# A change to a kernel

A Trainium2 kernel in raw Bass. Each change is traced through the code before it is run; then its result is given, and at the end why.

## The inputs

From the reference program:

~~~python
D_MODEL = 1024
BATCH = 1
SEQ = 512
DEPTH = 1
D_INNER = 2 * D_MODEL
SSD_HEAD_DIM = 64
SSD_HEADS = D_INNER // SSD_HEAD_DIM
SSD_GROUPS = 4
SSD_HEADS_PER_GROUP = SSD_HEADS // SSD_GROUPS
SSD_STATE = 128
CONV_WIDTH = 4
CHUNK = 128
XBC_WIDTH = D_INNER + 2 * SSD_GROUPS * SSD_STATE
DT_MIN = 0.001
DT_MAX = 0.1
POOL_WINDOWS = (2, 4, 8, 16)
POOL_GROUPS = len(POOL_WINDOWS)
POOL_WIDTH = D_MODEL
POOL_GROUP_WIDTH = POOL_WIDTH // POOL_GROUPS
N_BRANCHES = 2
D_FF = 4 * D_MODEL
N_MOD = 6
NORM_EPS = 1e-5
IN_SPLITS = (D_INNER,
             D_INNER + XBC_WIDTH,
             D_INNER + XBC_WIDTH + SSD_HEADS,
             D_INNER + XBC_WIDTH + SSD_HEADS + POOL_WIDTH)
IN_COLS = IN_SPLITS[-1] + N_BRANCHES * D_MODEL
ML_H = 4
ML_HD = D_MODEL // 8
ML_W = ML_H * ML_HD
ML_CONV = 4
ML_CHUNK = 64
ATT_H = 8
ATT_KV = 2
ATT_HD = 64
ATT_W = ATT_H * ATT_HD
WINDOW = 128
ATT_BLOCK = WINDOW
ROPE_THETA = 10000.0
MIX_W = ML_W + ATT_W
D_FF_2 = 2816
FFN_CONV = 3
def setup_inputs(seed=0):
    out = dict(first_inputs(seed))
    for name, value in second_inputs(seed + 1).items():
        if name != "x":
            out[name + "_2"] = value
    return out
def setup_inputs(seed=0):
    import zlib
    import numpy as np
    out = dict(_drawn_inputs(seed))
    spreads = {}
    factors = {'b_ada': 2.996,
     'conv_b': 8.0,
     'd_skip': 3.982,
     'ssd_norm_w': 3.702,
     'pre_mix_g_2': 4.133,
     'ml_conv_b_2': 64.0,
     'ml_i_b_2': 200.0,
     'ml_norm_g_2': 7.549,
     'attn_sinks_2': 4.611,
     'attn_norm_g_2': 4.135,
     'post_mix_g_2': 3.939,
     'pre_ffn_g_2': 2.952,
     'ffn_conv_b_2': 7.444,
     'post_ffn_g_2': 3.82}
    for name, (base, spread) in spreads.items():
        noise = np.random.default_rng([zlib.crc32(name.encode()), seed]).standard_normal(out[name].shape)
        drawn = base * np.exp(spread * noise) if base else spread * noise
        out[name] = __import__('jax').numpy.asarray(drawn.astype(out[name].dtype))
    for name, factor in factors.items():
        out[name] = (out[name] * factor).astype(out[name].dtype)
    return out
~~~

## The kernel

This version passes the check below. Parts that the changes do not touch are left out, as marked.

~~~python
from contextlib import ExitStack
import numpy as np
import concourse.bass as bass
from concourse import mybir
F32 = mybir.dt.float32
F32R = mybir.dt.float32r
ALU = mybir.AluOpType
ACT = mybir.ActivationFunctionType
AX_X = mybir.AxisListType.X
P = 128
D_MODEL = 1024
SEQ = 512
KD = D_MODEL // P
TC = SEQ // P
D_INNER = 2 * D_MODEL
# ... lines 16 to 21 left out
CONV_W = 4
# ... lines 23 to 28 left out
GATE0 = U0 + D_MODEL
D_FF = 4 * D_MODEL
FF_HALF = D_FF // P // 2
MH = 4
# ... lines 33 to 35 left out
AD = 64
# ... lines 37 to 50 left out
ADA_COLS = D_MODEL
class Unit:
    def __init__(self, name, weight, k0, kn, segs, act, ak0=0, token_major=False, first=True, last=True, tag=None,
                 halves=False):
        self.name, self.weight, self.k0, self.kn, self.segs = name, weight, k0, kn, segs
        self.act, self.ak0, self.token_major, self.first, self.last = act, ak0, token_major, first, last
        self.cols = sum(w + pad for _, w, pad in segs)
        self.tag = tag
        self.n_tiles = TC if token_major else (8 if act == "pool" else -(-self.cols // P))
        self.halves = halves
        self.n_jobs = 2 * self.n_tiles if halves else self.n_tiles
        assert kn * self.cols <= SLOT
def plan_units():
    u = [Unit("DT", "w_in", 0, KD, [(DT0, HEADS, 0)], "h")]
    def branch(g):
        return [Unit(f"Y{i}", "w_branch_ssd", 4 * g, 4, [(512 * i, 512, 0)], "yT", tag=(g, i)) for i in range(2)]
    for g in range(GROUPS):
        x0 = XBC0 + GW * g
        u += [Unit(f"X{i}", "w_in", 0, KD, [(x0 + 256 * i, 256, 0)], "h", tag=(g, i)) for i in range(2)]
        u += [Unit("BC", "w_in", 0, KD, [(B0 + STATE * g, STATE, 0), (C0 + STATE * g, STATE, 0)], "h", tag=(g, 0))]
        u += [Unit(f"Z{i}", "w_in", 4 * i, 4, [(GW * g, GW, 0)], "h", ak0=4 * i, token_major=True,
                   first=(i == 0), last=(i == 1), tag=(g, i)) for i in range(2)]
        if g:
            u += branch(g - 1)
    u += [Unit("U", "w_in", 0, KD, [(U0 + 256 * i, 256, 0)], "h", tag=i) for i in (2, 3, 0, 1)]
    u += branch(GROUPS - 1)
    u += [Unit("GS", "w_in", 0, KD, [(GATE0 + 256 * i, 256, 0)], "h", tag=i) for i in range(4)]
    u += [Unit("PW", "pool_w", 0, KD, [(0, 256, 0)], "pool")]
    u += [Unit("GP", "w_in", 0, KD, [(GATE0 + D_MODEL + 256 * i, 256, 0)], "h", tag=i) for i in range(4)]
# ... lines 80 to 87 stand in the diff
    u += [Unit("KV", "w_in_2", 0, KD, [(KV2, 256, 0)], "h", token_major=True)]
    u += [Unit(f"QA{i}", "w_in_2", 4 * i, 4, [(QA2, 512, 0)], "h", ak0=4 * i, token_major=True,
               first=(i == 0), last=(i == 1)) for i in range(2)]
    u += [Unit("GA", "w_in_2", 0, KD, [(GATES2, MH, 32 - MH), (GATES2 + MH, MH, 0)], "h")]
    u += [Unit("QK", "w_in_2", 0, KD, [(256 * i, 256, 0)], "h", tag=i) for i in range(4)]
    u += [Unit(f"V{i}", "w_in_2", 4 * i, 4, [(2 * MW, MW, 0)], "h", ak0=4 * i, token_major=True,
               first=(i == 0), last=(i == 1)) for i in range(2)]
    u += [Unit(f"O{i}", "w_in_2", 4 * i, 4, [(3 * MW, MW, 0)], "h", ak0=4 * i, token_major=True,
               first=(i == 0), last=(i == 1)) for i in range(2)]
    u += [Unit("WO", "w_out_2", 0, KD, [(256 * i, 256, 0)], "h", tag=i) for i in range(4)]
    for half in range(2):
        u += [Unit("FU", "w_up_2", 0, KD, [(P * (G2_HALF * half + i), P, 0), (D_FF_2 + P * (G2_HALF * half + i), P, 0)],
                   "h", tag=(half, i)) for i in range(G2_HALF)]
        u += [Unit("FD", "w_down_2", G2_HALF * half + 6 * j, (6, G2_HALF - 6)[j], [(256 * i, 256, 0)], "hidden2",
                   ak0=6 * j, first=(j == 0), last=(j == 1), tag=(half, i)) for i in range(4) for j in range(2)]
# ... lines 103 to 119 left out
    at, out = 0, {}
# ... lines 121 to 126 left out
def constants():
    out = np.zeros((P, N_CONST), np.float32)
    def put(name, value):
        at, n = CONST_AT[name]
# ... lines 131 to 138 left out
    half = AD // 2
    inv = np.float32(10000.0) ** (-np.arange(half, dtype=np.float32) / np.float32(half))
    ang = np.arange(SEQ, dtype=np.float32)[:, None] * inv.astype(np.float32)[None, :]
    put("cos", np.cos(ang).reshape(TC, P, half).transpose(1, 0, 2))
    put("sin", np.sin(ang).reshape(TC, P, half).transpose(1, 0, 2))
# ... lines 144 to 149 left out
def ada_slots(at):
    both = (0, 1)
    up0, dn0 = at["UP"][0], at["DN"][0]
    up1, dn1, fu0 = at["UP"][8], at["DN"][8], at["FU"][0]
# ... lines 154 to 166 left out
def plan_steps(units):
    before, mid, end = ({u.n: [] for u in units} for _ in range(3))
    at = {}
    for u in units:
        at.setdefault(u.name, []).append(u.n)
    def find(name, g=0):
        return at[name][g]
    def slot(s):
        return (mid, end)[s % 2][s // 2]
    def square_sums(norm, units_of):
        for pair, n in enumerate(units_of[:-1]):
            mid[n + 1].append(("sumsq", (norm, pair)))
        return [("sumsq", (norm, KD // 2 - 1))]
    def all_sums(norm):
        return [("sumsq", (norm, pair)) for pair in range(KD // 2)]
    before[0] += all_sums(0) + [("norm", 0)]
    mid[find("X0")] += [("dt_turn", 0), ("dt_gates", 0)]
    mid[find("X1")] += [("dt_sums", 0)]
    end[find("X1")] += [("seg_rows", 0)]
    mid[find("BC")] += [("seg_fill", 0)]
    for g in range(GROUPS):
        for t in range(4):
            slot(2 * find("X1", g) + t).append(("xs_turn", (g, t)))
        end[find("BC", g)] += [("silu", g)]
        mid[find("Z0", g)] += [("b_turn", g)]
    for g in range(GROUPS):
        scan = 2 * find("Z0", g) + 1
        turns = 2 * (find("X0", g + 1) if g + 1 < GROUPS else at["U"][0])
        for i in range(TC):
            slot(scan + i).append(("ssd_scores", (g, i)))
            slot(scan + i + 1).append(("ssd_out", (g, i)))
            slot(scan + i + 2).append(("ssd_norm", (g, i)))
            slot(max(scan + i + 3, turns + i)).append(("ssd_turn", (g, i)))
    for n, t in enumerate(WINDOW_ORDER):
# ... lines 201 to 208 stand in the diff
    end[at["QK"][0]] += [("rope_q", 2), ("rope_q", 3), ("ml_exp", 0)]
    mid[at["QK"][1]] += [("ml_columns", 0)]
    for hd in range(MH):
        slot(2 * at["QK"][3] + hd).append(("k_turn", hd))
    first = 2 * at["QK"][1]
    for q in range(2 * TC):
        slot(first + q).append(("att_scores", q))
        slot(first + q + 1).append(("att_exp", q))
        slot(first + q + 2).append(("att_turn", q))
        slot(first + q + 3).append(("att_out", q))
    for i in range(TC):
        slot(first + 2 * i + 5).append(("att_square", i))
        slot(first + 2 * i + 6).append(("att_norm", i))
        slot(first + 10 + i).append(("att_join", i))
    for c in range(TC):
        slot(2 * at["V1"][0] + c).append(("ml_scores", c))
        slot(2 * at["V1"][0] + c + 1).append(("ml_out", c))
    end[at["O1"][0]] += [("heads", 0)]
    before[at["WO"][0]] += [("att_hi", 0)] + [("join", c) for c in range(TC)] + [("join_last", 0)]
    wo = at["WO"][0]
    mid[wo] += all_sums(3)[:-1]
    mid[wo + 1] += [all_sums(3)[-1], ("norm", 3)]
    mid[wo + 2] += [("sumsq", (4, 0)), ("sumsq", (4, 1))]
    mid[wo + 3] += [("sumsq", (4, 2))]
    before[at["FU"][0]] += [("sumsq", (4, 3)), ("norm", 4)] + all_sums(5) + [("norm", 5)]
    last = square_sums(6, at["FD"][9::2]) + [("norm", 6)]
    ada_due = (at["UP"][0], at["FU"][0])
    for p, n in enumerate(ada_slots(at)):
        mid[n].append(("ada_piece", p))
        if p + 2 < 80:
            end[n].append(("ada_load", p + 2))
        if p % 8 == 7:
            (end[n] if n + 1 in ada_due else mid[n + 1]).append(("ada_sum", p // 8 + 2))
    rank = ["silu", "b_turn", "ssd_out", "ssd_scores", "xs_turn", "ssd_turn", "rope_q", "ml_columns", "att_turn", "att_out",
            "att_scores", "k_turn", "att_join", "ml_out", "ml_scores"]
    for steps in (*mid.values(), *end.values()):
        by_rank(steps, rank)
    end[at["OUT"][3]].append(("cross", 1))
    end[at["DN"][15]].append(("cross", 2))
    order = [s for u in units for s in before[u.n] + mid[u.n] + end[u.n]] + last
    return before, mid, end, last, order
BANKS_OF = {"ada_sum": "B", "dt_turn": "A", "dt_sums": "A", "seg_rows": "A", "b_turn": "A", "ssd_scores": "ABC",
            "ssd_out": "DBC", "ssd_turn": "A", "rope_k": "A", "rope_q": "A", "ml_columns": "AD", "k_turn": "A",
            "att_scores": "BC", "att_turn": "BC", "att_out": "D", "ml_scores": "BC", "ml_out": "DBACAC",
# ... lines 253 to 256 left out
def build(nc, stream, w_ada, w_ada2, x_in, params_in, consts_in, out):
    units = plan_units()
    before, mid, end, last, order = plan_steps(units)
    bank_use, used = {}, {b: 0 for b in "ABCD"}
    for stage in before[0][:4] + [("ada_sum", 1), ("ada_sum", 0)] + [s for s in order if s not in before[0][:4]]:
# ... lines 262 to 265 left out
        elif name == "sumsq":
            banks = "D" if item == sum_stage(item[0]) else ""
# ... lines 268 to 271 left out
        for b in banks:
            bank_use[stage].append((b, used[b]))
# ... lines 274 to 277 left out
    for u in units:
        unit_at.setdefault(u.name, []).append(u.n)
    with ExitStack() as ctx:
        def alloc(stack, name, shape, dt=F32):
            return stack.enter_context(nc.sbuf_tensor(name, [P] + list(shape), dt))
        x = alloc(ctx, "x", [KD, SEQ])
        h_hi, h_lo = (alloc(ctx, f"h_{s}", [KD, SEQ], F32R) for s in ("hi", "lo"))
# ... lines 285 to 290 left out
        half = alloc(ctx, "half", [24 * CONV_W + 24 + 8 * CONV_W + 8 + MH])
# ... lines 292 to 297 left out
        tmp = alloc(ctx, "tmp", [4, SEQ])
# ... lines 299 to 349 left out
        with ExitStack() as s7:
            s7.enter_context(nc.sbuf_tensor("skip7", [P, 2 * G2_HALF * SEQ + SEQ], F32))
            ysum = alloc(s7, "ysum", [KD, SEQ])
        main = [ctx.enter_context(nc.psum_tensor(f"main{i}", [P, SEQ], F32)) for i in range(4)]
        aux = {b: ctx.enter_context(nc.psum_tensor(f"aux{b}", [P, SEQ], F32)) for b in "ABCD"}
        def sem(name):
            return ctx.enter_context(nc.semaphore(name))
# ... lines 357 to 359 left out
        aux_free = {b: sem(f"aux_free{b}") for b in "ABCD"}
# ... lines 361 to 363 left out
        (par_in, x_in_sem, hi_done, lo_done, unit_done, dve_chain, act_chain, pool_chain, ada_used, conv_a,
         conv_d, conv_t, conv_s, turned, x_ready, ysum_ready, norm_sq, norm_use, norm_add, norm_rt, norm_tmp,
         norm_hi, norm_lo, cs_t, dt_f, dt_x, dt_e, dt_s, dt_acs, dt_last, seg_e, mix, pre_x, y_ready,
# ... lines 367 to 372 left out
         add_half, rt_half, root_half, tmp_half, hi_half, lo_half, id_half, lo_pool) = [
            sem(n) for n in (
                "par_in x_in_sem hi_done lo_done unit_done dve_chain act_chain pool_chain ada_used conv_a conv_d "
                "conv_t conv_s turned x_ready ysum_ready norm_sq norm_use norm_add norm_rt norm_tmp norm_hi norm_lo "
# ... lines 377 to 382 left out
                "x_half sq_half add_half rt_half root_half tmp_half hi_half lo_half id_half lo_pool "
# ... lines 384 to 398 left out
        cw_half = half[:, 0:96]
        cb_half = half[:, 96:120]
        mw_half = half[:, 120:152]
        mb_half = half[:, 152:160]
        mn_half = half[:, 160:164]
# ... lines 404 to 420 left out
        acts = {"h": (h_hi, h_lo), "yT": (yt_hi, yt_lo), "pool": (p_hi, p_lo), "pv": (v_hi, v_lo),
                "mixed": (p_hi, p_lo), "hidden": (f_hi, f_lo), "hidden2": (g_hi, g_lo)}
        NORMS = [("x", 0, 0, "h"), ("x", 1, 3, "h"), ("x", 2, 6, "h"), ("x", None, None, "x"),
                 ("ysum", 3, None, "add"), ("x", 4, 9, "h"), ("ysum", 5, None, "add")]
        eps_both, weight_both, nothing = small[:, 20:21], small[:, 24:32], small[:, 36:52]
        NORM_EPS_OF = [pc("eps1"), pc("eps1"), eps_both, pc("eps1"), pc("eps2"), pc("eps2"), pc("eps2")]
        X_AT = [0, 8, 24, 24, None, 40, None]
        Y_AT = {4: 8, 6: 24}
        split_norms = [n for n, v in enumerate(NORMS) if v[3] == "h"]
        crossing = {unit_at["OUT"][3]: 1, unit_at["DN"][15]: 2}
        half_cols = (slice(0, SEQ // 2), slice(SEQ // 2, SEQ))
        root, r_col = small[:, 52:56], small[:, 56:60]
# ... lines 433 to 438 stand in the diff
            return (lo_pool if k % 2 else lo_half), KD // 2 * (i - 1) + k // 2 + 1
        def crossed(sem_a, sem_b, i, h, k):
            return (sem_a, KD * (i - 1) + k + 1) if h == 0 else (sem_b, KD * i + k + 1)
        turn_of = {}
        for g in range(GROUPS):
            for t in range(4):
# ... lines 445 to 455 left out
        row_i, row_f, row_m, row_b = (flat_k[0:MH, SEQ * n:SEQ * (n + 1)] for n in range(4))
        row_e, row_t, row_z = (flat_v[0:MH, SEQ * n:SEQ * (n + 1)] for n in range(3))
        @block.sync
        def _(sp):
            def load_unit(u):
# ... lines 461 to 463 left out
                k = u.kn * u.cols
# ... lines 465 to 477 left out
            for u in units:
                if u.name == "OUT" and u.tag == 2:
# ... lines 480 to 488 left out
        def _(pool):
            chain = [0]
            def link(ins):
                chain[0] += 1
                ins.then_inc(pool_chain, 1)
                pool.wait_ge(pool_chain, chain[0])
            def split_lo(u):
                s = u.n % 2
                k = u.kn * u.cols
# ... lines 498 to 548 left out
            def att_hi(i, n):
                for c in range(TC):
                    pool.wait_ge(ja_hi, c + 1)
                    nc.gpsimd.tensor_tensor(h_lo[:, 4:8, chunk(c)], att_t[c], h_hi[:, 4:8, chunk(c)],
# ... lines 553 to 559 left out
                for name, item in steps:
                    n = count.get(name, 0)
                    count[name] = n + 1
                    if name in stages:
                        stages[name](item, n)
            def odd_lows(i):
# ... lines 566 to 572 stand in the diff
            for u in units:
                run(before[u.n])
                if u.n - 1 in crossing:
                    odd_lows(crossing[u.n - 1])
                if u.n + 1 < len(units):
                    split_lo(units[u.n + 1])
                run(sorted(mid[u.n], key=xdt_first))
                run(sorted(end[u.n], key=xdt_first))
        @block.tensor
        def _(pe):
            def take(stage, k):
                b, use = bank_use[stage][k]
                if use:
                    pe.wait_ge(aux_free[b], use)
                return aux[b], aux_full[b]
            def operands_ready(u):
                if u.act == "h":
                    n = sum(1 for v in split_norms if first_unit_after[v] <= u.n)
                    if u.name != "WO" and u.n not in first_unit_after.values():
                        pe.wait_ge(norm_hi, KD * n)
                        pe.wait_ge(norm_lo, KD * n)
# ... lines 594 to 598 left out
            def project(u, part, between=None):
# ... lines 600 to 603 left out
                wh = w_hi[:, s, 0:u.kn * u.cols].rearrange("p (k c) -> p k c", k=u.kn)
                wl = w_lo[:, s, 0:u.kn * u.cols].rearrange("p (k c) -> p k c", k=u.kn)
# ... lines 606 to 610 left out
                for t in jobs:
# ... lines 612 to 622 left out
                    for k in ks:
                        if t == 0 and u.n in (0, unit_at["FU"][0]):
                            m = sum(1 for v in split_norms if first_unit_after[v] < u.n)
                            pe.wait_ge(norm_hi, KD * m + k + 1)
                            pe.wait_ge(norm_lo, KD * m + k + 1)
# ... lines 628 to 635 left out
                        for a, w in ((ah, wh), (al, wh), (ah, wl)):
# ... lines 637 to 639 left out
                            if u.halves:
                                ins = nc.tensor.matmul(bank[:, 0:SEQ // 2], w[:, k, chunk(t % 2)], a[:, ka_, half_cols[t // 2]],
                                                       start=start, stop=stop)
                            elif u.token_major:
                                ins = nc.tensor.matmul(bank[:, 0:u.cols], a[:, ka_, chunk(t)], w[:, k, :], start=start, stop=stop)
                            else:
                                col = P * (t % 2) if u.act == "pool" else P * t
                                n = min(P, u.cols)
# ... lines 648 to 653 left out
            def column_sums(i, h):
# ... lines 655 to 659 left out
                for c in (2 * h, 2 * h + 1):
                    ins = nc.tensor.matmul(bank[:, c:c + 1], rstd[:, chunk(c)], ones[:, 0:1], start=True, stop=True)
                ins.then_inc(full, 1)
            def spread(i, h):
                bank, full = take(("cross", i), 2 * h + 1)
                pe.wait_ge(root_half, 2 * (i - 1) + h + 1)
                for c in (2 * h, 2 * h + 1):
                    ins = nc.tensor.matmul(bank[:, chunk(c)], r_col[:, c:c + 1].to_broadcast([P, P]), ident, start=True, stop=True)
                ins.then_inc(full, 1)
            def behind_norm(u, i, h, at_k):
                s = u.n % 2
                if h == 0:
# ... lines 672 to 678 stand in the diff
                    for a, w in ((h_hi, wh), (h_hi, wl), (h_lo, wh)):
                        if a is h_lo:
                            pe.wait_ge(*low_made(i, h, k))
# ... lines 682 to 696 stand in the diff
            def cross(u, v, i):
                project(u, 0)
                run(mid[u.n])
                run(end[u.n])
                project(u, 1, ((2, 3), {(2, 6): lambda: column_sums(i, 0), (3, 2): lambda: spread(i, 0)}))
                behind_norm(v, i, 0, {2: lambda: column_sums(i, 1), 5: lambda: spread(i, 1)})
                behind_norm(v, i, 1, {})
            def sumsq(item, n):
                i, pair = item
                if item == sum_stage(i):
                    bank, full = take(("sumsq", item), 0)
# ... lines 708 to 712 left out
                for k in range(2 * pair, 2 * pair + 2):
                    pe.wait_ge(norm_sq, KD * i + k + 1)
                    ins = nc.tensor.matmul(aux["D"][:, :], ones, tmp[:, k % 2, :], start=(k == 0), stop=(k == KD - 1))
                    ins.then_inc(norm_use if k < KD - 1 else aux_full["D"], 1)
            def ada_sum(s, n):
# ... lines 718 to 720 left out
                for t in range(KD):
                    ins = nc.tensor.matmul(bank[:, t:t + 1], acc[:, chunk(t)], ones[:, 0:1], start=True, stop=True)
                ins.then_inc(full, 1)
            def dt_turn(i, n):
                bank, full = take(("dt_turn", 0), 0)
                pe.wait_ge(dt_f, 1)
                for c in range(TC):
                    ins = nc.tensor.transpose(bank[:, HEADS * c:HEADS * (c + 1)], sq_out[0:HEADS, chunk(c)], ident[0:HEADS, 0:HEADS])
# ... lines 729 to 737 left out
            def seg_rows_(i, n):
                bank, full = take(("seg_rows", 0), 0)
                pe.wait_ge(seg_src, 1)
                for c in range(TC):
                    ins = nc.tensor.transpose(bank[:, chunk(c)], seg_left[:, c, :], ident)
                ins.then_inc(full, 1)
            def xs_turn(i, n):
# ... lines 745 to 748 left out
                for c in range(TC):
                    ins = nc.tensor.transpose(bank[:, chunk(c)], tmp[:, cn % 2, chunk(c)], ident)
                ins.then_inc(full, 1)
            def b_turn(g, n):
# ... lines 753 to 755 left out
                for c in range(TC):
                    ins = nc.tensor.transpose(bank[:, chunk(c)], bc[:, g % 2, 0, chunk(c)], ident)
                ins.then_inc(full, 1)
            def ssd_scores(i, n):
# ... lines 760 to 762 left out
                nc.tensor.matmul(bank[:, 0:P], bc[:, g % 2, 0, chunk(c)], bc[:, g % 2, 1, chunk(c)],
# ... lines 764 to 773 left out
            def ssd_out(i, n):
# ... lines 775 to 777 left out
                if c:
                    pe.wait_ge(st_ready, n)
                    nc.tensor.matmul(bank[:, :], bc[:, g % 2, 1, chunk(c)], state[:, :], start=True, stop=True).then_inc(full, 1)
# ... lines 781 to 950 left out
        def _(act):
            chain = [0]
            def link(ins):
                chain[0] += 1
                ins.then_inc(act_chain, 1)
                act.wait_ge(act_chain, chain[0])
            run_act = nc.scalar.activation
            def full(stage, k):
                b, use = bank_use[stage][k]
                act.wait_ge(aux_full[b], use + 1)
                return aux[b], aux_free[b]
# ... lines 962 to 964 left out
            def tile(j):
                act.wait_ge(main_full[j % 4], j // 4 + 1)
                return main[j % 4], main_free[j % 4]
            def split_hi(u):
                s = u.n % 2
                k = u.kn * u.cols
# ... lines 971 to 974 left out
            def convolve(u, t):
# ... lines 976 to 982 left out
                run_act(tmp[:, cn % 2, :], bank[:, :], ACT.Identity, bias=b, scale=w[:, 3:4]).then_inc(conv_a, 1)
                open_tanh.append(cn)
# ... lines 985 to 992 left out
            def evict(u, t):
# ... lines 994 to 996 left out
                elif u.name == "Z1":
# ... lines 998 to 1001 left out
                    run_act(z[:, t, :], bank[:, :], ACT.Tanh, scale=0.5).then_inc(z_t, 1)
# ... lines 1003 to 1007 left out
                elif u.name == "GS":
# ... lines 1009 to 1012 left out
                    link(run_act(tmp[:, k % 2, :], bank[:, :], ACT.Tanh, scale=0.5))
                    act.sem_inc(gate_t, 1)
                elif u.name == "PW":
                    bank, free = tile(j)
                    run_act(v_hi[:, t, :], bank[:, :], ACT.Copy, scale=pc("pool_scale", t, t + 1)).then_inc(pv_hi, 1)
                elif u.name == "GP":
# ... lines 1019 to 1021 left out
                    run_act(xs_tok[:, k // 4, k % 4, :], bank[:, :], ACT.Tanh, scale=0.5).then_inc(free, 1)
                elif u.name == "BP":
                    k = 2 * u.tag + t
                    act.wait_ge(mx_t, k + 1)
                    if k == 0:
                        act.wait_ge(*units_over(unit_at["PW"][0] + 1))
                    run_act(p_hi[:, k, :], x[:, k, :], ACT.Copy).then_inc(mx_hi, 1)
                elif u.name == "UP":
                    half_, i = u.tag
                    n = FF_HALF * half_ + 2 * i + t
# ... lines 1032 to 1046 stand in the diff
                elif u.name == "KV":
                    bank, free = tile(j)
                    run_act(va[:, t, :], bank[:, P:2 * P], ACT.Copy).then_inc(kv_ready, 1)
                elif u.name == "V1":
                    bank, free = tile(j)
                    act.wait_ge(col_ready, 1)
                    link(run_act(v1[:, t, :, 0:MD], bank[:, :].rearrange("p (h d) -> p h d", h=MH), ACT.Copy))
                    act.sem_inc(free, 1)
                    act.sem_inc(v_ready, 1)
                elif u.name == "O1":
# ... lines 1057 to 1059 left out
                    link(run_act(og[:, t, :], bank[:, :], ACT.Tanh, scale=0.5))
# ... lines 1061 to 1068 left out
                elif u.name == "FU":
# ... lines 1070 to 1075 left out
                    run_act(tmp[:, t, :], bank[:, :], ACT.Identity, bias=pc("ff_conv_b", col, col + 1),
                            scale=pc("ff_conv_w", 3 * col + 2, 3 * col + 3)).then_inc(gel_a, 1)
# ... lines 1078 to 1098 left out
            def sumsq(item, n):
                i, pair = item
# ... lines 1101 to 1105 left out
                for k in range(2 * pair, 2 * pair + 2):
# ... lines 1107 to 1119 left out
                    run_act(to, a[:, k, :], ACT.Square,
                            scale=weight_both[:, k:k + 1] if i == 2 else 1.0).then_inc(norm_sq, 1)
            def norm(i, n):
                kind = NORMS[i][3]
                bank, free = full(("sumsq", sum_stage(i)), 0)
                if i == 0:
                    act.wait_ge(both_in, 1)
                    run_act(weight_both, weight_both, ACT.Sqrt, bias=pc("eps2"))
                run_act(rstd[:, :], bank[:, :], ACT.Sqrt, bias=NORM_EPS_OF[i], scale=1.0 / D_MODEL).then_inc(norm_rt, 1)
                if kind == "h":
                    m = split_norms.index(i)
                    shift = mod_at(NORMS[i][2])
                    if i:
                        act.wait_ge(*units_over(first_unit_after[i]))
                    for k in range(KD):
                        act.wait_ge(norm_tmp, KD * m + k + 1)
                        run_act(h_hi[:, k, :], tmp[:, 2 + k % 2, :], ACT.Identity, bias=shift[:, k:k + 1]).then_inc(norm_hi, 1)
            def cross(u, v, i):
                def square(k, h):
                    if h == 0:
                        act.wait_ge(x_half, 2 * (i - 1) + k - KD + 3)
                        act.wait_ge(norm_add, (KD - 1) * SPREAD.index(i) + k - 2)
                    else:
                        act.wait_ge(x_ready, X_AT[i] - KD + k + 1)
                    cols = half_cols[h]
                    run_act(tmp[:, k % 2, cols], x[:, k, cols], ACT.Square,
                            scale=weight_both[:, k:k + 1] if i == 2 else 1.0).then_inc(norm_sq if h else sq_half, 1)
# ... lines 1147 to 1161 stand in the diff
                run_act(small[:, 21:22], ones[:, 0:1], ACT.Sqrt)
                square(KD - 2, 0)
                square(KD - 1, 0)
                root_of(0)
                j = u.job0 + 1
                act.wait_ge(main_full[j % 4], j // 4 + 1)
# ... lines 1168 to 1177 left out
            def dt_gates(i, n):
# ... lines 1179 to 1181 left out
                link(run_act(edec[:, :, :], edec[:, :, :], ACT.Exp, scale=-1.0))
                run_act(edec[:, :, :], edec[:, :, :], ACT.Ln, bias=ones[:, 0:1]).then_inc(dt_e, 1)
# ... lines 1184 to 1196 left out
            def select(n):
                g, c = n // TC, n % TC
                run_act(seg_lhs[:, n % 2, :], seg_left[:, c, :], ACT.Copy, scale=cc("group_of", g, g + 1)).then_inc(seg_l, 1)
# ... lines 1200 to 1233 left out
            def ssd_norm(i, n):
                g, c = i
                act.wait_ge(y_rs, n + 1)
                run_act(z[:, c, :], z[:, c, :], ACT.Copy, scale=ss[:, 2:3]).then_inc(y_norm, 1)
            def ssd_turn(i, n):
# ... lines 1239 to 1242 left out
                run_act(yt_hi[:, :, chunk(c)], y_turned[:, :, :], ACT.Copy).then_inc(yt_h, 1)
# ... lines 1244 to 1278 left out
            def ml_gates(i, n):
# ... lines 1280 to 1282 left out
                run_act(row_e, row_e, ACT.Ln, bias=ones[0:MH, 0:1]).then_inc(mg_e, 1)
            def ml_exp(i, n):
# ... lines 1285 to 1288 left out
                run_act(quant[96:96 + MH, :], row_m, ACT.Exp, scale=-1.0).then_inc(mg_s, 1)
# ... lines 1290 to 1299 left out
            def att_hi(i, n):
                act.wait_ge(*units_over(unit_at["WO"][0]))
                for c in range(TC):
                    act.wait_ge(ja_t, c + 1)
                    run_act(h_hi[:, 4:8, chunk(c)], att_t[c], ACT.Copy).then_inc(ja_hi, 1)
            def join(c, n):
                act.wait_ge(jn_t, c + 1)
                run_act(h_hi[:, 0:4, chunk(c)], tmp[:, c, :].rearrange("p (t d) -> p t d", t=4), ACT.Copy).then_inc(jn_hi, 1)
# ... lines 1308 to 1322 left out
            run_act(cst[:, :, :].rearrange("p a k -> p (a k)"), par[:, 0:2 * KD],
                    ACT.Tanh, scale=0.5).then_inc(cs_t, 1)
# ... lines 1325 to 1350 left out
        def _(dve):
            chain = [0]
            def link(ins):
                chain[0] += 1
                ins.then_inc(dve_chain, 1)
                dve.wait_ge(dve_chain, chain[0])
            stt, tt, ts = nc.vector.scalar_tensor_tensor, nc.vector.tensor_tensor, nc.vector.tensor_scalar
# ... lines 1358 to 1361 left out
            def tile(j):
                dve.wait_ge(main_full[j % 4], j // 4 + 1)
                return main[j % 4], main_free[j % 4]
# ... lines 1365 to 1380 left out
            def finish_silu():
# ... lines 1382 to 1396 left out
                stt(dst, tmp[:, 2 + cn % 2, :], 1.0, acc, ALU.add, ALU.mult).then_inc(conv_s, 1)
# ... lines 1398 to 1541 left out
            def ada_sum(s, n):
# ... lines 1543 to 1546 left out
                if s in (1, 4, 7, 10):
                    link(stt(mul[:, MULS[s][0], :], mod_at(s), 1.0, pc(MULS[s][1]), ALU.add, ALU.mult))
# ... lines 1549 to 1555 left out
            def sumsq(item, n):
                i, pair = item
                if i in SPREAD:
                    for k in range(max(1, 2 * pair), 2 * pair + 2):
# ... lines 1560 to 1562 left out
            def reciprocal_root(i):
                dve.wait_ge(norm_rt, i - 1 if i > 2 else 1)
                link(nc.vector.reciprocal(rstd[:, :], rstd[:, :]))
                dve.sem_inc(aux_free["D"], 1)
            def norm(i, n):
                src, m_, _, kind = NORMS[i]
                a = x if src == "x" else ysum
                scale = pc("norm_final") if m_ is None else mul[:, m_, :]
                if i:
                    reciprocal_root(i)
                if kind == "x":
                    for k in range(KD):
                        stt(x[:, k, :], x[:, k, :], scale[:, k:k + 1], rstd[:, :], ALU.mult, ALU.mult).then_inc(x_ready, 1)
                elif kind == "add":
                    for k in range(KD):
                        link(stt(ysum[:, k, :], ysum[:, k, :], scale[:, k:k + 1], rstd[:, :], ALU.mult, ALU.mult))
                        tt(x[:, k, :], x[:, k, :], ysum[:, k, :], ALU.add).then_inc(x_ready, 1)
                else:
                    m = split_norms.index(i)
                    shift = mod_at(NORMS[i][2])
                    if i:
                        dve.wait_ge(*units_over(first_unit_after[i]))
                    for k in range(KD + 1):
                        if k < KD:
                            if k >= 2:
                                dve.wait_ge(norm_lo, KD * m + k - 1)
                            stt(tmp[:, 2 + k % 2, :], x[:, k, :], scale[:, k:k + 1], rstd[:, :], ALU.mult,
                                ALU.mult).then_inc(norm_tmp, 1)
                        if k:
                            dve.wait_ge(norm_hi, KD * m + k)
                            dve.wait_ge(norm_tmp, KD * m + k)
                            stt(h_lo[:, k - 1, :], tmp[:, 2 + (k - 1) % 2, :], shift[:, k - 1:k], h_hi[:, k - 1, :],
                                ALU.add, ALU.subtract).then_inc(norm_lo, 1)
            def cross(u, v, i):
                m = split_norms.index(i)
                gate = mul[:, 6, :] if u.name == "OUT" else mod_at(5)
                scale, shift = mul[:, NORMS[i][1], :], mod_at(NORMS[i][2])
                spread = [None, None]
                def evict_half(k, h):
                    j = u.job0 + 2 * h + k - (KD - 2)
                    bank, free = tile(j)
                    cols = half_cols[h]
                    link(stt(x[:, k, cols], bank[:, 0:SEQ // 2], gate[:, k:k + 1], x[:, k, cols], ALU.mult, ALU.add))
                    dve.sem_inc(free, 1)
                    dve.sem_inc(x_ready if h else x_half, 1)
                def add_square(k, h):
# ... lines 1609 to 1612 left out
                    cols = half_cols[h]
                    link(tt(rstd[:, cols], rstd[:, cols], tmp[:, k % 2, cols], ALU.add))
                    dve.sem_inc(norm_add if h else add_half, 1)
                def invert(h):
                    c = slice(2 * h, 2 * h + 2)
                    dve.wait_ge(rt_half, 2 * (i - 1) + h + 1)
                    nc.vector.reciprocal(r_col[:, c], root[:, c]).then_inc(root_half, 1)
                def product(k, h):
# ... lines 1621 to 1633 stand in the diff
                    if h == 0 and k % 2:
                        return
# ... lines 1636 to 1642 stand in the diff
                    dve.wait_ge(x_back, 16)
                evict_half(KD - 2, 0)
                add_square(KD - 2, 0)
                evict_half(KD - 1, 0)
                add_square(KD - 1, 0)
# ... lines 1648 to 1671 stand in the diff
                dve.sem_inc(free, 1)
                dve.sem_inc(dt_x, 1)
            def dt_gates(i, n):
                dve.wait_ge(dt_e, 1)
                link(stt(dt[:, :, :], dt[:, :, :], 0.0, edec[:, :, :], ALU.max, ALU.add))
                stt(dta[:, :, :], dt[:, :, :], -1.0, each(cdec[:, 0, :], TC), ALU.mult, ALU.mult).then_inc(dt_s, 1)
# ... lines 1678 to 1903 left out
            def gate_heads(c):
                dve.wait_ge(og_t, c + 1)
                stt(hm[:, c, :], og[:, c, :], 1.0, hm[:, c, :], ALU.add, ALU.mult).then_inc(ml_out, 1)
# ... lines 1907 to 1988 left out
        at = 0
# ... lines 1990 to 2000 left out
        at, n = PARAM_AT[name]
# ... lines 2002 to 2014 left out
    at, _ = PARAM_AT["gate_b"]
# ... lines 2016 to 2039 left out
~~~

## The check

Each version is built for the chip and then run in the instruction-level simulator with its race detector on. The run must end, and the outputs must be finite and agree with the reference within bounds. A version can fail by a data race, a semaphore race, a deadlock, NaN or inf, wrong values, a read of memory that it has not written, or a refusal by the build. The simulator fills memory that was never written with NaN and refuses most reads of bytes that still belong to an earlier tile.

## Change 1, to the kernel above

~~~diff
--- before.py
+++ after.py
@@ -80,8 +80,7 @@
     u += [Unit("BP", "w_branch_pool", 0, KD, [(256 * i, 256, 0)], "pv", tag=i) for i in range(4)]
     u += [Unit("OUT", "w_out", 0, KD, [(256 * i, 256, 0)], "mixed", tag=i, halves=(i == 3)) for i in range(4)]
     for half in range(2):
-        u += [Unit("UP", "w_up", 0, KD, [(256 * (8 * half + i), 256, 0)], "h", tag=(half, i),
-                   halves=(half == 0 and i == 0)) for i in range(8)]
+        u += [Unit("UP", "w_up", 0, KD, [(256 * (8 * half + i), 256, 0)], "h", tag=(half, i)) for i in range(8)]
         u += [Unit("DN", "w_down", FF_HALF * half + 8 * j, 8, [(256 * i, 256, 0)], "hidden", ak0=8 * j,
                    first=(j == 0), last=(j == 1), tag=(half, i), halves=(half == 1 and i == 3))
               for i in range(4) for j in range(2)]
@@ -201,8 +200,8 @@
         slot(2 * at["U"][0] + 3 + n).append(("window", t))
     slot(2 * at["U"][0] + 3 + KD).append(("window_last", 0))
     for pair in range(3):
-        end[at["OUT"][pair]].append(("sumsq", (1, pair)))
-        end[at["DN"][9 + 2 * pair]].append(("sumsq", (2, pair)))
+        (mid[at["OUT"][pair + 1]] if pair < 2 else end[at["OUT"][2]]).append(("sumsq", (1, pair)))
+        (mid[at["DN"][10 + 2 * pair]] if pair < 2 else end[at["DN"][13]]).append(("sumsq", (2, pair)))
     mid[at["QA0"][0]] += [("rope_k", 0)]
     end[at["GA"][0]] += [("rope_q", 0), ("rope_q", 1), ("ml_gates", 0)]
     mid[at["QK"][0]] += [("ml_scan", 0)]
@@ -433,6 +432,8 @@
         first_unit_after = {0: 0, 1: unit_at["UP"][0], 2: unit_at["KV"][0], 5: unit_at["FU"][0]}
         def chunk(c):
             return slice(P * c, P * (c + 1))
+        def sweep_slot(h, k):
+            return aux["CDA"[k % 3]][:, 0:SEQ // 2] if h else tmp[:, 2 + k % 2, half_cols[(k // 2) % 2]]
         def low_made(i, h, k):
             if h:
                 return norm_lo, KD * i + k + 1
@@ -566,7 +567,7 @@
                 cols = half_cols[0]
                 for k in range(1, KD, 2):
                     pool.wait_ge(id_half, KD // 2 * (i - 1) + k // 2 + 1)
-                    nc.gpsimd.tensor_tensor(h_lo[:, k, cols], tmp[:, 2 + k % 2, cols], h_hi[:, k, cols],
+                    nc.gpsimd.tensor_tensor(h_lo[:, k, cols], sweep_slot(0, k), h_hi[:, k, cols],
                                             ALU.subtract).then_inc(lo_pool, 1)
             link(nc.gpsimd.memset(small[:, 60:64], -0.5))
             split_lo(units[0])
@@ -672,7 +673,8 @@
                     pe.wait_ge(lo_done, u.n + 1)
                 wh = w_hi[:, s, 0:u.kn * u.cols].rearrange("p (k c) -> p k c", k=u.kn)
                 wl = w_lo[:, s, 0:u.kn * u.cols].rearrange("p (k c) -> p k c", k=u.kn)
-                for t in (2 * h, 2 * h + 1):
+                tiles = (2 * h, 2 * h + 1) if u.token_major else (0, 1)
+                for t in tiles:
                     j = u.job0 + t
                     pe.wait_ge(main_free[j % 4], j // 4)
                 for k in range(KD):
@@ -682,15 +684,15 @@
                         elif w is wh:
                             pe.wait_ge(*crossed(hi_half, norm_hi, i, h, k))
                         start, stop = k == 0 and a is h_hi and w is wh, k == KD - 1 and a is h_lo
-                        for t in (2 * h, 2 * h + 1):
+                        for t in tiles:
                             j = u.job0 + t
                             bank = main[j % 4]
                             if u.token_major:
                                 ins = nc.tensor.matmul(bank[:, 0:u.cols], a[:, k, chunk(t)], w[:, k, :], start=start, stop=stop)
                             else:
-                                ins = nc.tensor.matmul(bank[:, 0:SEQ // 2], w[:, k, chunk(t % 2)], a[:, k, half_cols[h]],
+                                ins = nc.tensor.matmul(bank[:, half_cols[h]], w[:, k, chunk(t)], a[:, k, half_cols[h]],
                                                        start=start, stop=stop)
-                            if stop:
+                            if stop and (h or u.token_major):
                                 ins.then_inc(main_full[j % 4], 1)
                     if k in at_k:
                         at_k[k]()
@@ -1032,15 +1034,9 @@
                     k = 2 * i + t
                     if n >= 2:
                         act.wait_ge(hid_t, n - 1)
-                    if u.halves:
-                        for h in range(2):
-                            bank, free = tile(j + 2 * h)
-                            link(run_act(tmp[:, n % 2, half_cols[h]], bank[:, 0:SEQ // 2], ACT.Relu))
-                            act.sem_inc(free, 1)
-                    else:
-                        bank, free = tile(j)
-                        link(run_act(tmp[:, n % 2, :], bank[:, :], ACT.Relu))
-                        act.sem_inc(free, 1)
+                    bank, free = tile(j)
+                    link(run_act(tmp[:, n % 2, :], bank[:, :], ACT.Relu))
+                    act.sem_inc(free, 1)
                     if half_ and k == 0:
                         act.wait_ge(*units_over(unit_at["DN"][7] + 1))
                     run_act(f_hi[:, k, :], tmp[:, n % 2, :], ACT.Square).then_inc(hid_hi, 1)
@@ -1147,15 +1143,13 @@
                 def root_of(h):
                     bank, free = full(("cross", i), 2 * h)
                     c = slice(2 * h, 2 * h + 2)
-                    link(run_act(root[:, c], bank[:, c], ACT.Sqrt, bias=NORM_EPS_OF[i], scale=1.0 / D_MODEL))
-                    act.sem_inc(free, 1)
-                    act.sem_inc(rt_half, 1)
+                    run_act(root[:, c], bank[:, c], ACT.Sqrt, bias=NORM_EPS_OF[i], scale=1.0 / D_MODEL).then_inc(rt_half, 1)
                 def high(k, h):
                     act.wait_ge(*crossed(tmp_half, norm_tmp, i, h, k))
-                    run_act(h_hi[:, k, half_cols[h]], tmp[:, 2 + k % 2, half_cols[h]], ACT.Identity,
+                    run_act(h_hi[:, k, half_cols[h]], sweep_slot(h, k), ACT.Identity,
                             bias=mod_at(NORMS[i][2])[:, k:k + 1]).then_inc(hi_half if h == 0 else norm_hi, 1)
                     if h == 0 and k % 2:
-                        run_act(tmp[:, 2 + k % 2, half_cols[h]], tmp[:, 2 + k % 2, half_cols[h]], ACT.Identity,
+                        run_act(sweep_slot(h, k), sweep_slot(h, k), ACT.Identity,
                                 bias=mod_at(NORMS[i][2])[:, k:k + 1]).then_inc(id_half, 1)
                 run(mid[u.n])
                 run(end[u.n])
@@ -1621,13 +1615,14 @@
                     cols = half_cols[h]
                     if k == 0:
                         spread[h] = full(("cross", i), 2 * h + 1)
-                    if k >= 2:
-                        dve.wait_ge(*low_made(i, h, k - 2))
-                    ins = stt(tmp[:, 2 + k % 2, cols], x[:, k, cols], scale[:, k:k + 1], spread[h][0][:, cols], ALU.mult, ALU.mult)
-                    if k == KD - 1:
+                    lag = 3 if h else 4
+                    if k >= lag:
+                        dve.wait_ge(*low_made(i, h, k - lag))
+                    ins = stt(sweep_slot(h, k), x[:, k, cols], scale[:, k:k + 1], spread[h][0][:, cols], ALU.mult, ALU.mult)
+                    if k == KD - 1 and h:
                         link(ins)
                         dve.sem_inc(spread[h][1], 1)
-                        dve.sem_inc(norm_tmp if h else tmp_half, 1)
+                        dve.sem_inc(norm_tmp, 1)
                     else:
                         ins.then_inc(norm_tmp if h else tmp_half, 1)
                 def low(k, h):
@@ -1636,7 +1631,7 @@
                     cols = half_cols[h]
                     dve.wait_ge(*crossed(hi_half, norm_hi, i, h, k))
                     dve.wait_ge(*crossed(tmp_half, norm_tmp, i, h, k))
-                    stt(h_lo[:, k, cols], tmp[:, 2 + k % 2, cols], shift[:, k:k + 1], h_hi[:, k, cols], ALU.add,
+                    stt(h_lo[:, k, cols], sweep_slot(h, k), shift[:, k:k + 1], h_hi[:, k, cols], ALU.add,
                         ALU.subtract).then_inc(lo_half if h == 0 else norm_lo, 1)
                 run(mid[u.n])
                 if u.name == "OUT":
@@ -1648,24 +1643,27 @@
                 run(end[u.n])
                 invert(0)
                 evict_half(KD - 2, 1)
-                for k in range(KD):
-                    product(k, 0)
+                for k in range(KD + 1):
+                    if k < KD:
+                        product(k, 0)
                     if k == 4:
                         add_square(KD - 1, 1)
-                    if k:
-                        low(k - 1, 0)
+                    if k >= 2:
+                        low(k - 2, 0)
                     if k == 2:
                         add_square(KD - 2, 1)
                         evict_half(KD - 1, 1)
-                    if k == 6:
+                    if k == 7:
                         invert(1)
-                low(KD - 1, 0)
                 dve.wait_ge(*units_over(v.n))
-                for k in range(KD):
-                    product(k, 1)
-                    if k:
-                        low(k - 1, 1)
-                low(KD - 1, 1)
+                for k in range(KD + 2):
+                    if k < KD:
+                        product(k, 1)
+                    if k >= 2:
+                        low(k - 2, 1)
+                dve.wait_ge(norm_lo, KD * (i + 1))
+                for b in "CDA":
+                    dve.sem_inc(aux_free[b], 1)
             def dt_turn(i, n):
                 bank, free = full(("dt_turn", 0), 0)
                 link(tt(dt[:, :, :], bank[:, 0:TC * HEADS].rearrange("p (c h) -> p c h", c=TC), each(pc("dt_bias"), TC), ALU.add))
~~~

### Trace

1. The hunks, in order.
 - `plan_units`: the first UP loses `halves`, so it has 2 jobs instead of 4.
 - `plan_steps`: square sums of norms 1 and 2, pairs 0 and 1, move to the `mid` list of a later unit; pair 2 stays at an `end`.
 - `sweep_slot(h, k)`: h=0 gives quarter slots of `tmp[:, 2:4]`; h=1 gives columns 0:256 of aux C, D, A.
 - GpSimd `odd_lows`: reads `sweep_slot(0, k)`.
 - PE `behind_norm`: `tiles`, output columns, `main_full` increments.
 - ACT UP eviction: one branch, full bank.
 - ACT `root_of`: no aux_free increment, no link. `high`: new slots.
 - DVE `product`: lag 4 or 3; only h=1 frees its spread bank. `low`: new slots.
 - DVE loops: lows lag by two, `invert(1)` at k=7, then `aux_free` of C, D, A.

2. Square sums. Pair 0 of norm 1 goes from the end of OUT[0] to the middle of OUT[1], pair 1 to the middle of OUT[2], pair 2 to the end of OUT[2]. For norm 2 the places are DN[10], DN[12], DN[13]. DN index 8+2i+j finishes its columns at j=1, so DN[9], DN[11], DN[13] complete pairs 0, 1, 2 and each sum still follows its data. `square(6, 0)` waits `norm_add` at 7*index+4; k=1..5 are added before it. The order among pairs is unchanged.

3. Job numbers. OUT[3] has jobs J..J+3 and UP[0] now has J+4, J+5. Those map to the banks of J and J+1, released by `evict_half(6, 0)` and `evict_half(7, 0)`. At h=0 PE waits `main_free[j % 4]` for j//4, which those evictions supply before the half-0 sweep. At h=1 the same wait is already met. The assignment of `job0` is left out; `n_jobs` is the printed count.

4. Does the second half's `start` destroy the first half's sum? Half 0 writes `bank[:, 0:256]` for all eight k before `behind_norm(v, i, 1)` begins. Half 1 has `start` at k=0 and writes 256:512 of the same bank. The Trainium skill (PSUM page) says such a matmul clears bits over the 2 KiB bank, not data. Half 0 needs no further accumulation, so both halves stay intact.

5. `main_full` for UP: `if stop and (h or u.token_major)` increments once per tile, at h=1, k=7. ACT then takes `tile(j)` once, reads all 512 columns and increments `free` once. For KV, `tiles` is (0,1) then (2,3), one increment each. The counts agree, and `chunk(t)` for t=0,1 stays inside the 256 weight columns.

6. Half-0 slots. k=0..3 take (2,lo), (3,lo), (2,hi), (3,hi); k=4 returns to (2,lo) and k=7 to (3,hi). `product(4, 0)` waits `low_made(i, 0, 0)`, an even low issued on DVE at iteration 2. `product(5, 0)` waits `lo_pool` for k=1, `product(7, 0)` for k=3. An even low itself waits `hi_half`, and an odd one follows `id_half`, so ACT has left the slot. GpSimd uses the same function, so it reads the slot that ACT rewrote. All of this is SBUF.

7. Can `invert(1)` at k=7 hang the crossing? It needs `root_of(1)`, hence PE `column_sums(1)` after PE's k=2, hence the lows of 0..2 and `add_square(7, 1)`. DVE issues low(2) and that addition at iteration 4. There `product(4)` needs only low(0); earlier it needed low(2). Products 5..7 need lows 1..3, with high(3) and its identity. PE spread(1) stands after k=5 and needs low(5) from GpSimd and low(4), issued at iteration 6, none of which needs spread(1). The ACT order between highs and `root_of(1)` is partly left out. Up to `invert(1)` DVE waits for no high later than 4, as before, and it has now issued all eight products by then, so an ACT order that served the old loop is also served here.

8. Half-1 slots. k=0..7 use C,D,A,C,D,A,C,D. `product(3, 1)` waits norm_lo at KD*i+1, which is low(0), issued at iteration 2. `product(7, 1)` waits low(4), issued at iteration 6. At k=8 and 9 low(6) and low(7) run. No wait is for a later instruction of DVE itself.

9. Bank conflicts in that rotation. `high(k, 1)` reads bank k%3 after `norm_tmp`; `low(k, 1)` waits for that high; `product(k+3)` waits for that low. While ACT reads bank k%3, DVE can only be in products k+1, k+2 or lows k-1, k-2, which lie in the other two banks (low(k-2) shares product(k+1)'s bank, both DVE). PE then writes main banks only.

10. Are old contents of C, D, A finished with? If `cross` holds C, D, A, B in that order, C has column_sums(0), read by `root_of(0)`, whose `rt_half` DVE awaited in `invert(0)`. A has column_sums(1), read before `invert(1)`'s wait is met. D holds spread(0), last read by `product(7, 0)`, no longer linked. Is `product(1, 1)` ordered after that read? `invert(1)` follows product(7,0) on DVE, whose queue is strict FIFO (TensorE page); its `root_half` releases PE spread(1), whose `aux_full` DVE awaits in `product(0, 1)`. The read precedes the write through that chain.

11. Free counts. `root_of` used to free two banks and `product` two. Now `product(7, 1)` frees bank 3 of the stage and the tail frees C, D, A once each: four again. The `BANKS_OF` entry for `cross` is left out, and it must have B last for each bank to be freed once. The tail waits `norm_lo` at KD*(i+1), which is 16 for i=1 and 24 for i=2, so ACT and DVE reads have ended. PE's next `take` of each bank waits for that increment, so no earlier use can meet it.

12. Operand legality. `product` has x in SBUF and the spread in PSUM, fp32 out to PSUM: one PSUM tensor input, as the PSUM page allows. `low` reads one PSUM slot and `h_hi` in SBUF. ACT reads PSUM with a pointer bias. GpSimd never sees h=1, since `odd_lows` calls `sweep_slot(0, k)`. Each slot is written over 0:256 before it is read.

13. The removed link in `root_of`: its readers go through `rt_half`, incremented on completion. `product(7, 0)` now signals `tmp_half` on completion; `high(7, 0)` still receives its eighth count.

14. Weighing. No printed line shows a hazard. The riskiest access is the DVE write to aux D after spread(0) was read without a freed bank; the `root_half` to `aux_full` chain closes it, and `dve.wait_ge(norm_lo, KD * (i + 1))` closes the hand-back. The residual doubt is the unprinted bank list of `cross`, where a different set would strand a bank and hang. The forecast is that the version passes.

Verdict before the run: it passes the check (chance of passing: 80 in 100).

### Result

The version passed the check. It also gave the right result on a Trainium2 chip.

## Why change 1 passed

A near version failed with a data race:

~~~text
PsumBankConflict: PSUM bank conflict (core 0): Activation READ(auxC) and the earlier DVE WRITE(auxC) both use PSUM bank 6, partitions 0-31, and nothing orders them: the earlier instruction is DVE instruction #491 and engine Activation is only synchronized with DVE instructions through #489.
[cut]
~~~

From that version to this one:

~~~diff
--- before.py
+++ after.py
@@ -434,6 +434,5 @@
             return slice(P * c, P * (c + 1))
         def sweep_slot(h, k):
-            cols = half_cols[(k // 2) % 2]
-            return aux["CD"[k % 2]][:, cols] if h else tmp[:, 2 + k % 2, cols]
+            return aux["CDA"[k % 3]][:, 0:SEQ // 2] if h else tmp[:, 2 + k % 2, half_cols[(k // 2) % 2]]
         def low_made(i, h, k):
             if h:
@@ -1617,11 +1616,12 @@
                     if k == 0:
                         spread[h] = full(("cross", i), 2 * h + 1)
-                    if k >= 4:
-                        dve.wait_ge(*low_made(i, h, k - 4))
+                    lag = 3 if h else 4
+                    if k >= lag:
+                        dve.wait_ge(*low_made(i, h, k - lag))
                     ins = stt(sweep_slot(h, k), x[:, k, cols], scale[:, k:k + 1], spread[h][0][:, cols], ALU.mult, ALU.mult)
-                    if k == KD - 1:
+                    if k == KD - 1 and h:
                         link(ins)
                         dve.sem_inc(spread[h][1], 1)
-                        dve.sem_inc(norm_tmp if h else tmp_half, 1)
+                        dve.sem_inc(norm_tmp, 1)
                     else:
                         ins.then_inc(norm_tmp if h else tmp_half, 1)
@@ -1663,6 +1663,6 @@
                         low(k - 2, 1)
                 dve.wait_ge(norm_lo, KD * (i + 1))
-                dve.sem_inc(aux_free["C"], 1)
-                dve.sem_inc(aux_free["D"], 1)
+                for b in "CDA":
+                    dve.sem_inc(aux_free[b], 1)
             def dt_turn(i, n):
                 bank, free = full(("dt_turn", 0), 0)
~~~

The easiest place to break is the second-half sweep, where the Scalar engine reads a PSUM slot while the Vector engine writes products ahead of it.

In the near version `aux["CD"[k % 2]][:, cols]` put products 0 and 2 in bank C, in different columns. The wait began only at k=4, so product(2, 1) was issued before low(0, 1). `high(0, 1)` waits only for the first `norm_tmp` of the half. The message fits: a Scalar read of auxC, synchronised through DVE #489, against DVE write #491. Those are likely `high(0, 1)` and product(2, 1); the message does not name them.

The deciding rule is in the PSUM page and the message: Scalar and Vector accesses collide by bank and 32-partition quadrant, whatever the columns.

Now `aux["CDA"[k % 3]]` gives three consecutive products three banks, and `lag = 3 if h else 4` makes product(k+3) wait for low(k). `low` waits for high(k) through `crossed(hi_half, norm_hi, i, h, k)`. So the Scalar read of a bank ends before the Vector engine writes it again. Products k+1 and k+2 and the two preceding lows use the other two banks.

The borrowed banks go back to TensorE only after `dve.wait_ge(norm_lo, KD * (i + 1))`. The near version on a chip: not run.

The trace in hindsight. The forecast was right. Step 9 decided it: it compared banks, not columns, and closed the pair that the near version left open.

Step 10 rested on a left-out line with its "If `cross` holds C, D, A, B in that order". The frees point elsewhere: the near version released both spread banks in `product` and C and D at the tail, so spread(0) was likely in A and the two column sums in C and D. Step 14 carried the guess on as "aux D after spread(0) was read". The order holds either way, because `invert(0)` and `invert(1)` await both roots, and `invert(1)` follows product(7, 0) on DVE and its `root_half` releases PE spread(1), whose `aux_full` DVE awaits in product(0, 1).

The pass settles step 11's doubt that a bank might be stranded, and in the simulator step 7's about the left-out Scalar order.

To carry over. When a rotating scratch slot moves from SBUF to PSUM, count slots in banks rather than columns: check that every product issued ahead of the other engine's read lies in another bank, and that the reuse wait covers that read.
